# A change to a kernel

A Trainium2 kernel in raw Bass. Each change is traced through the code before it is run; then its result is given, and at the end why.

## The inputs

From the reference program:

~~~python
D_MODEL = 1024
BATCH = 1
SEQ = 1024
DEPTH = 2
DEC_BATCH = 8
DEC_SEQ = 4
PAST_LEN = 256
PAGE_SIZE = 128
N_A_LAYERS = DEPTH // 2
N_B_LAYERS = DEPTH - N_A_LAYERS
SGU_CHUNK = 128
SGU_GROUPS = 8
SGU_GROUP_DIM = D_MODEL // SGU_GROUPS
N_HEADS = 16
HEAD_DIM = D_MODEL // N_HEADS
SB_BLOCK = 128
SB_BIAS_INIT = -8.0
D_FF = ((8 * D_MODEL // 3 + 255) // 256) * 256
NORM_EPS = 1e-6
kernel_name = 'yoco_sgu_stickbreaking_decode_step'
_drawn_inputs = setup_inputs
def setup_inputs(seed: int = 0) -> dict:
    key = jax.random.key(seed)
    ks = jax.random.split(key, 24)
    n_pages = PAST_LEN // PAGE_SIZE
    n_used = DEC_BATCH * n_pages
    n_phys = (n_used * 5) // 4
    def w(k, shape, fan_in):
        return jax.random.normal(k, shape, jnp.float32) * (fan_in ** -0.5)
    def gain(k, shape):
        return 1.0 + 0.02 * jax.random.normal(k, shape, jnp.float32)
    perm = jax.random.permutation(ks[4], n_phys)[:n_used]
    page_table = perm.reshape(DEC_BATCH, n_pages).astype(jnp.int32)
    return {
        'x_prompt': jax.random.normal(ks[0], (BATCH, SEQ, D_MODEL), jnp.float32),
        'x_sample': jax.random.normal(ks[1], (DEC_BATCH, DEC_SEQ, D_MODEL), jnp.float32),
        'cache_k': jax.random.normal(ks[2], (n_phys, PAGE_SIZE, N_HEADS, HEAD_DIM), jnp.float32),
        'cache_v': jax.random.normal(ks[3], (n_phys, PAGE_SIZE, N_HEADS, HEAD_DIM), jnp.float32),
        'page_table': page_table,
        'norm_mix_g': gain(ks[5], (DEPTH, D_MODEL)),
        'a_w_in': w(ks[6], (N_A_LAYERS, D_MODEL, 2 * D_MODEL), D_MODEL),
        'a_v_g': gain(ks[7], (N_A_LAYERS, D_MODEL)),
        'a_ws': w(ks[8], (N_A_LAYERS, SGU_GROUPS, SGU_CHUNK, SGU_CHUNK), SGU_CHUNK),
        'a_bs': 1.0 + 0.02 * jax.random.normal(ks[9], (N_A_LAYERS, SGU_GROUPS, SGU_CHUNK), jnp.float32),
        'a_w_out': w(ks[10], (N_A_LAYERS, D_MODEL, D_MODEL), D_MODEL),
        'kv_norm_g': gain(ks[11], (D_MODEL,)),
        'w_k': w(ks[12], (D_MODEL, D_MODEL), D_MODEL),
        'w_v': w(ks[13], (D_MODEL, D_MODEL), D_MODEL),
        'b_w_q': w(ks[14], (N_B_LAYERS, D_MODEL, D_MODEL), D_MODEL),
        'b_sb_bias': SB_BIAS_INIT + 0.1 * jax.random.normal(ks[21], (N_B_LAYERS, N_HEADS), jnp.float32),
        'b_w_o': w(ks[15], (N_B_LAYERS, D_MODEL, D_MODEL), D_MODEL),
        'norm_ffn_g': gain(ks[16], (DEPTH, D_MODEL)),
        'w_gate': w(ks[17], (DEPTH, D_MODEL, D_FF), D_MODEL),
        'w_up': w(ks[18], (DEPTH, D_MODEL, D_FF), D_MODEL),
        'w_down': w(ks[19], (DEPTH, D_FF, D_MODEL), D_FF),
        'norm_final_g': gain(ks[20], (D_MODEL,)),
    }
def setup_inputs(seed=0):
    import zlib
    import numpy as np
    out = dict(_drawn_inputs(seed))
    spreads = {}
    factors = {'cache_k': 6.479,
     'cache_v': 5.131,
     'a_v_g': 8.328,
     'a_bs': 4.701,
     'kv_norm_g': 7.724,
     'b_w_q': 4.004,
     'b_sb_bias': 8.0,
     'norm_ffn_g': 3.193,
     'norm_final_g': 8.565}
    for name, (base, spread) in spreads.items():
        noise = np.random.default_rng([zlib.crc32(name.encode()), seed]).standard_normal(out[name].shape)
        drawn = base * np.exp(spread * noise) if base else spread * noise
        out[name] = __import__('jax').numpy.asarray(drawn.astype(out[name].dtype))
    for name, factor in factors.items():
        out[name] = (out[name] * factor).astype(out[name].dtype)
    return out
~~~

## The kernel

This version passes the check below. Parts that the changes do not touch are left out, as marked.

~~~python
from contextlib import ExitStack
import concourse.bass as bass
from concourse import mybir
P = 128
F32 = mybir.dt.float32
F32R = mybir.dt.float32r
BF16 = mybir.dt.bfloat16
I32 = mybir.dt.int32
ALU = mybir.AluOpType
ACT = mybir.ActivationFunctionType
D = 1024
KT = D // P
SEQ = 1024
DB, DL = 8, 4
RS = DB * DL
# ... lines 16 to 19 left out
HEADS, HD = 16, 64
PAIRS = HEADS // 2
# ... lines 22 to 24 left out
PAST, PAGE = 256, 128
PAGES = PAST // PAGE
EPS = 1e-6
TB = 512
# ... lines 29 to 93 left out
U_K = 6
O_ORDER = (3, 0, 1, 2, 4, 5, 6, 7)
PG = 4
Y_ROWS = (P, P, P, P, P, P, P, P, RS)
# ... lines 98 to 161 left out
SC = DB * 2 * DL
# ... lines 163 to 166 left out
def yoco_step(nc, x_prompt, x_sample, cache_k, cache_v, page_table, norm_mix_g, a_w_in, a_v_g, a_ws, a_bs, a_w_out,
# ... lines 168 to 171 left out
    with ExitStack() as ctx:
        def sb(name, shape, dt=F32, where=ctx):
            return where.enter_context(nc.sbuf_tensor(name, shape, dt))
        def sem(name):
            return ctx.enter_context(nc.semaphore(name))
# ... lines 177 to 185 left out
        with ExitStack() as in_h:
            kq = sb("kq", [P, 2, 4, SEQ], F32R, in_h)
            k_s = sb("k_s", [P, 2, RS], where=in_h)
# ... lines 189 to 202 left out
        ident = sb("ident", [P, P])
# ... lines 204 to 218 left out
        with ExitStack() as sgu:
# ... lines 220 to 222 left out
            with ExitStack() as load:
                x_in = sb("x_in", [P, RT, D], where=load)
                xs_in = sb("xs_in", [RS, D], where=load)
# ... lines 226 to 239 left out
        with ExitStack() as tail:
            v_row = sb("v_row", [P, RT + 1, P], where=tail)
            q_blk = sb("q_blk", [P, DB, 2 * DL], where=tail)
            s_wide = sb("s_wide", [P, 3 * SC + 32 - 2 * DL], where=tail)
            s_row = sb("s_row", [P, 2, P], where=tail)
            s_bias = sb("s_bias", [1, DB, 2, DL], where=tail)
            s_mask = sb("s_mask", [RS, DB, 2, DL], where=tail)
            page_ids = sb("page_ids", [1, DB * PAGES], I32, tail)
# ... lines 248 to 266 left out
        with ExitStack() as att:
# ... lines 268 to 272 left out
            staged = sb("staged", [P, 3, 3, P], where=att)
            k_row = sb("k_row", [P, 3, P], where=att)
            k_page = sb("k_page", [P, 2 * PG, P], where=att)
# ... lines 276 to 281 stand in the diff
        k_first, q_first = zb_flat[:, 0:R], zb_flat[:, R:2 * R]
        k_row_first = sp[:].rearrange("p n e t -> p (n e t)")[:, 0:(RT + 1) * P].rearrange("p (c m) -> p c m", m=P)
        o_t = scratch
# ... lines 285 to 313 left out
        o_dram = nc.dram_tensor("o_kept", (PAIRS - 1, P, R), F32, kind="Internal").ap()
        kept_hi = nc.dram_tensor("kept_hi", (NJ // 2, P, D), F32, kind="Internal").ap()
        kept_lo = nc.dram_tensor("kept_lo", (NJ // 2, P, D), F32, kind="Internal").ap()
        ys_row = r_row[0:RS, 0:D]
        ps = ctx.enter_context(nc.psum_tensor("ps", [P, 6, TB], F32))
        aux = ctx.enter_context(nc.psum_tensor("aux", [P, 2, TB], F32))
# ... lines 320 to 386 left out
        k_s_done = sem("k_s_done")
# ... lines 388 to 413 left out
        q_blk_zero = sem("q_blk_zero")
        q_blk_done = sem("q_blk_done")
# ... lines 416 to 421 stand in the diff
        s_spd = sem("s_spd")
        s_c = sem("s_c")
# ... lines 424 to 426 left out
        s_turned = sem("s_turned")
# ... lines 428 to 519 left out
        def _(sync):
# ... lines 521 to 545 left out
            for b in range(DB):
                sync.dma_start(ws_s[DL * b:DL * b + DL, :, DL * b:DL * b + DL],
                               ws_t[0:DL, :, 0:DL]).then_inc(ws_s_in, 16)
# ... lines 549 to 575 left out
            def store_part(j):
                at, half = j // 2, j % 2
                sync.wait_ge(pre_ready, j + 1)
                for kept, part in zip((kept_hi, kept_lo), pre_parts(j)[1:3]):
                    sync.dma_start(kept[at][:, half * HALF:half * HALF + HALF], as32(part)).then_inc(pre_out, 16)
# ... lines 581 to 673 left out
            def v_pages(p, used=None):
                for n in range(DB * PAGES):
                    load_page(cv2, p, n, v_page[:, n, :], vp_in, s_pv if n == 0 and used is not None else None, used)
            for rnd in range(2):
                k_pages(0, rnd)
            v_pages(0)
            def pair(p, c):
# ... lines 681 to 683 left out
                if not isinstance(p, int) or p > 0:
# ... lines 685 to 691 left out
                if isinstance(p, int) and p == PAIRS - 2:
# ... lines 693 to 697 left out
            for p in range(1, PAIRS - 1):
                pair(p, p % 2)
            sync.wait_ge(z_done, NS * (PAIRS - 1))
# ... lines 701 to 704 left out
            k_pages(PAIRS - 1, 2, aux_at(PAIRS - 1, ("p", 0), False) + 1)
            k_pages(PAIRS - 1, 3, aux_at(PAIRS - 1, ("p", 1), False) + 1)
# ... lines 707 to 715 left out
            slab(R_O + U_TILES[1], R_O + U_TILES[1], 1, chunk_done, 9 * (PAIRS - 1) + NC)
# ... lines 717 to 721 left out
            sync.dma_start(h[:, 1, :], h_dram[1]).then_inc(h_back[1], 16)
            sync.wait_ge(in_ready, 32 + 6)
# ... lines 724 to 730 stand in the diff
            sync.wait_ge(c_done, NS * PAIRS)
            unit_load(1, 0)
            sync.wait_ge(unit_done, 3 * NC)
            for n in (1, 2):
                for dst, kept in ((w_hi, kept_hi), (w_lo, kept_lo)):
                    src = kept[ds(kept_at(R_O + n), 1)].rearrange("o p d -> (o p) d")[:, U_K * P:]
                    at, w = (KT - U_K) * (n - 1) * P, (KT - U_K) * P
                    sync.dma_start(as32(dst[:, 0, at:at + w]), src).then_inc(slab_in[0], 16)
# ... lines 739 to 761 left out
        def _(pool):
            gp = nc.gpsimd
            gp.memset(ident[:], 0.0)
# ... lines 765 to 772 left out
            gp.affine_select(out=ident[:], in_=ident[:], pattern=[[-1, P]], compare_op=ALU.not_equal, fill=1.0,
# ... lines 774 to 779 left out
            gp.tensor_copy(ident_b[:], ident[:])
# ... lines 781 to 783 left out
            def split(q, step, i, par, gain, scaled):
                at = q + step * i
                half = at // 2 if isinstance(at, int) else q // 2 + (step // 2) * i
                pool.wait_ge(raw_in[par], 16 * (half + 1))
                if q >= 2:
                    f = FREED[q - 2]
                    pool.wait_ge(tile_done, f if isinstance(i, int) and i == 0
# ... lines 791 to 801 left out
                pool.wait_ge(w_hi_done, at + 1)
# ... lines 803 to 808 left out
            for n in range(2):
                pool.wait_ge(aux_out, X_WS + n + 1)
                part = ws_t[:, 4 * n:4 * n + 4, :]
# ... lines 812 to 890 left out
        def _(pe):
            mm = nc.tensor.matmul
# ... lines 893 to 923 left out
            def to_rows(src, x, par):
                for rnd in range(3):
                    aux_free(x + rnd)
                    bank = aux[:, (par + rnd) % 2, :]
                    if rnd < 2:
                        for c in range(4):
                            at = (4 * rnd + c) * P
# ... lines 931 to 936 left out
            nc.tensor.transpose(aux[:, 0, 0:7 * KT], gain_rows[:], ident[0:7 * KT, 0:7 * KT]).then_inc(aux_done, 1)
            for r in range(RT):
                pe.wait_ge(x_in_s[r], 16)
                for n in range(2):
                    x = X_ROWS + 2 * r + n
                    aux_free(x)
                    for c in range(4):
                        at = (4 * n + c) * P
# ... lines 945 to 992 left out
            pe.wait_ge(ws_s_in, 16 * DB)
# ... lines 994 to 1012 left out
            def turned_part(c, half, j):
# ... lines 1014 to 1019 left out
                rows = Y_ROWS[b]
# ... lines 1021 to 1043 left out
            def ffn(layer, event, t_before):
                t0 = T_FFN[layer]
                pairs = (ps[:, 0:2], ps[:, 2:4], ps[:, 4:6], aux[:, 0:2])
                def product(u, m, bank, fresh):
# ... lines 1048 to 1050 left out
                    for k in range(HK):
# ... lines 1052 to 1058 left out
                        for c in range(2):
                            for n, (w, x) in enumerate(((hi, x_hi), (hi, x_lo), (lo, x_hi))):
                                last = mm(pairs[bank][:, c, 0:QC], w[:, ks], x[:, k, c * QC:c * QC + QC],
                                          start=(fresh and k == 0 and n == 0), stop=(k == HK - 1 and n == 2),
                                          skip_group_check=True)
# ... lines 1064 to 1127 left out
                def down(i):
                    t = t0 + KT * i
                    for n in range(KT):
# ... lines 1131 to 1135 left out
                        for f in range(2):
# ... lines 1137 to 1141 left out
                            for c in range(NC):
                                for m, (w, x) in enumerate(((hi, hid_hi), (hi, hid_lo), (lo, hid_hi))):
                                    last = mm(out[:, c, 0:CH], w[:, ns], x[:, c * CH:c * CH + CH],
# ... lines 1145 to 1150 left out
                    last_sums(t0 + KT * (FP - 1))
            ffn(0, 2, T_WOUT)
            xb = aux[:, 0, :]
# ... lines 1154 to 1159 stand in the diff
                    pe.wait_ge(kq_ready, 6 * p + 6)
                if s > 0 or not isinstance(p, int) or p > 0:
                    pe.wait_ge(zb_done, NS * p + s)
                diag = P * j >= TB * b
                for m, (kn, qn) in enumerate(((K_HI, Q_HI), (K_HI, Q_LO), (K_LO, Q_HI))):
                    for e in range(2):
                        rows = slice(HD * e, HD * e + HD)
                        last = mm(ps[:, e, c0:TB], kq[rows, c, kn, P * j:P * j + P],
                                  kq[rows, c, qn, TB * b + c0:TB * b + TB],
                                  start=(m == 0), stop=(m == 2 and not diag), skip_group_check=True)
                if diag:
                    for e in range(2):
                        last = mm(ps[:, e, c0:c0 + P], ident_b[:], mask_b[:], start=False, stop=True,
                                  skip_group_check=True)
                last.then_inc(z_done, 1)
            def take_later(p, c, s):
# ... lines 1176 to 1178 left out
                if first and (s > 0 or not isinstance(p, int) or p > 0):
                    pe.wait_ge(t_done, NS * p + s)
                for x in range(2):
                    for e in range(2):
                        last = mm(ps[:, 2 + e, c0:TB], neg_tri_r[:], sp_parts[s % 2][:, x, e, c0:TB],
                                  start=(first and x == 0), stop=(x == 1), skip_group_check=True)
                last.then_inc(c_done, 1)
            def carry(p, c, s):
# ... lines 1187 to 1190 left out
                for x in range(2):
                    for e in range(2):
                        last = mm(ps[:, 2 + e, c0:TB], neg_rest_r[:], sp_parts[s % 2][:, x, e, c0:TB],
                                  start=False, stop=(x == 1), skip_group_check=True)
                last.then_inc(carry_done, 1)
            def values(p, c, s):
# ... lines 1197 to 1202 left out
                if first and (s > 0 or not isinstance(p, int) or p > 0):
                    pe.wait_ge(o_out, 2 * p + (1 - b))
                for x in range(2):
                    for e in range(2):
                        last = mm(ps[:, 4 + e, c0:TB], v_part[:, j, 2 * e:2 * e + 2, :].rearrange("p n d -> p (n d)"),
                                  a_part[:, x, e, c0:TB], start=(first and x == 0), stop=(j == 0 and x == 1),
                                  skip_group_check=True)
                last.then_inc(pv_done, 1)
            def turn_rows(bank, src, rnd):
                for n in range(3 if rnd < 2 else 2):
                    last = nc.tensor.transpose(bank[:, n * P:n * P + P], src[:, n * P:n * P + P], ident[:])
                if rnd == 2:
                    last = nc.tensor.transpose(bank[0:RS, 2 * P:3 * P], src[:, 2 * P:2 * P + RS], ident[:])
# ... lines 1216 to 1231 stand in the diff
                kind, r = item
                if at == 0 and (not isinstance(p, int) or p > 0):
                    pe.wait_ge(chunk_out, 9 * p)
                elif at == 0:
                    pe.wait_ge(aux_out, X_ATT)
                elif order[at - 1][0] == "c":
                    pe.wait_ge(chunk_out, 9 * p + order[at - 1][1] + 1)
                elif order[at - 1][0] == "u":
                    pe.wait_ge(unit_out, order[at - 1][1] + 1)
                else:
                    pe.wait_ge(aux_out, aux_at(p, order[at - 1], more) + 1)
                if kind == "c":
                    n, chunk = divmod(r, NC)
# ... lines 1245 to 1252 left out
                    for k in range(KT):
                        ks = slice(k * P, k * P + P)
                        for m, (w, x) in enumerate(((hi, in_hi), (hi, in_lo), (lo, in_hi))):
                            last = mm(xb[:, 0:CW[chunk]], w[:, ks], x[:, k, cols],
                                      start=(k == 0 and m == 0), stop=(k == KT - 1 and m == 2), skip_group_check=True)
                    last.then_inc(chunk_done, 1)
                elif kind == "u":
# ... lines 1260 to 1263 left out
                    for k in range(U_K):
                        ks = slice(k * P, k * P + P)
                        for m, (w, x) in enumerate(((hi, in_hi), (hi, in_lo), (lo, in_hi))):
                            last = mm(xb[:, 0:CH], w[:, ks], x[:, k, chunk * CH:chunk * CH + CH],
                                      start=(k == 0 and m == 0), stop=(k == U_K - 1 and m == 2), skip_group_check=True)
                    last.then_inc(unit_done, 1)
                elif kind == "p":
                    pe.wait_ge(kp_in[r % 2], 16 * PG * (2 * p + r // 2 + 1))
                    for i in range(PG):
                        last = nc.tensor.transpose(xb[:, i * P:i * P + P], k_page[:, PG * (r % 2) + i, :], ident[:])
# ... lines 1274 to 1277 left out
            def sample_start(p, c):
                pe.wait_ge(q_blk_done, 3 * p + 3)
                if not isinstance(p, int) or p > 0:
                    pe.wait_ge(s_out, p)
                mm(zs.rearrange("p (j n) -> p j n", j=3), neg_ones[0:1, :],
                   s_bias[:].rearrange("o b e l -> o (b e l)").unsqueeze(1).to_broadcast([1, 3, SC]),
                   start=True, stop=False, skip_group_check=True)
                mm(zs[0:RS, 2 * SC:3 * SC], ident[0:RS, 0:RS], s_mask[:].rearrange("p b e l -> p (b e l)"),
                   start=False, stop=False, skip_group_check=True)
            def sample_later(p, c):
                pe.wait_ge(s_spd, p + 1)
                mm(zs[:, 0:2 * SC], neg_tri[:], s_sp[:, 0:2, :].rearrange("p j n -> p (j n)"),
                   start=False, stop=False, skip_group_check=True)
                mm(zs[:, 0:SC], neg_ones[:], s_sp[:, 1, :], start=False, stop=False, skip_group_check=True)
                mm(zs[:, 0:2 * SC].rearrange("p (j n) -> p j n", j=2), neg_ones[0:RS, :],
                   s_sp[0:RS, 2:3, :].to_broadcast([RS, 2, SC]), start=False, stop=False, skip_group_check=True)
                mm(zs[0:RS, 2 * SC:3 * SC], neg_tri[0:RS, 0:RS], s_sp[0:RS, 2, :], start=False, stop=True,
                   skip_group_check=True).then_inc(s_c, 1)
            def sample_values(p, c, more):
                pe.wait_ge(s_ad, p + 1)
                pe.wait_ge(vp_in, 16 * DB * PAGES * (p + 1))
                pe.wait_ge(aux_out, aux_at(p, ("v", 2), more) + 1)
                for half in range(2):
                    for j in range(PAGES + 1):
                        for g in range(4):
                            b = 4 * half + g
                            last = mm(o_rows[32 * g:32 * g + 32, half, :],
                                      s_wide[:, j * SC + b * 2 * DL:j * SC + b * 2 * DL + 32],
                                      v_page[:, b * PAGES + j, :] if j < PAGES else v_row[:, RT, :],
                                      start=(half == 0 and j == 0), stop=(j == PAGES), skip_group_check=True)
                last.then_inc(s_pv, 1)
            def sample_turned(p, c):
                pe.wait_ge(s_rows, p + 1)
                for half in range(2):
                    last = nc.tensor.transpose(o_turned[:, half, :], s_row[:, half, :], ident[:])
                last.then_inc(s_turned, 1)
            def pair(p, c, past=True):
# ... lines 1315 to 1327 left out
                x_turn(p, c, ("c", 1), True)
                take_later(p, c, 0)
                scores(p, c, 2)
# ... lines 1331 to 1337 stand in the diff
                take_later(p, c, 1)
                x_turn(p, c, ("c", 2), True)
                values(p, c, 0)
# ... lines 1341 to 1343 left out
                sample_scores(p, c, 0)
                take_later(p, c, 2)
                x_turn(p, c, ("p", 2), True)
                sample_scores(p, c, 1)
# ... lines 1348 to 1360 left out
                sample_scores(p, c, 2)
                x_turn(p, c, ("k", 1), True)
                carry(p, c, 4)
                scores(p, c, 7)
                take_later(p, c, 5)
                sample_scores(p, c, 3)
# ... lines 1367 to 1372 stand in the diff
                x_turn(p, c, ("k", 2), True)
                scores(p, c, 9)
                carry(p, c, 6)
# ... lines 1376 to 1392 left out
            def last_pair(p, c):
# ... lines 1394 to 1402 left out
                values(q, o, 10)
                x_turn(p, c, ("c", 1), False)
                scores(p, c, 2)
# ... lines 1406 to 1412 stand in the diff
                sample_scores(p, c, 0)
                values(p, c, 0)
                x_turn(p, c, ("p", 1), False)
# ... lines 1416 to 1422 left out
                carry(p, c, 2)
                take_later(p, c, 3)
# ... lines 1425 to 1438 stand in the diff
                take_later(p, c, 5)
                sample_values(p, c, False)
# ... lines 1441 to 1472 left out
            def rows_of_first(x, src, ready):
                pe.wait_ge(tile_out, ready)
                for rnd in range(3):
                    aux_free(x + rnd)
                    turn_rows(aux[:, (x + rnd) % 2, :], src[:, CS[rnd]:CS[rnd] + CW[rnd]], rnd)
# ... lines 1478 to 1485 left out
            for p in range(1, PAIRS - 1):
                pair(p, p % 2)
            last_pair(PAIRS - 1, 1)
            pe.wait_ge(aux_out, X_NORM[4])
            pe.wait_ge(unit_out, NC * len(U_TILES))
            for i, n in enumerate(O_ORDER):
# ... lines 1492 to 1502 left out
                for k in range(first_k, KT):
                    if i == 0:
                        pe.wait_ge(in_ready, 32 + k + 1)
                    at = k if n not in (1, 2) else (KT - U_K) * (n - 1) + k - U_K
# ... lines 1507 to 1514 left out
        def _(act):
# ... lines 1516 to 1527 left out
            def rows_out(x, par, dst):
                for rnd in range(3):
                    act.wait_ge(aux_done, x + rnd + 1)
# ... lines 1531 to 1534 left out
                    else:
                        nc.scalar.copy(dst[0:RS, RT, :], bank[0:RS, 0:P]).then_inc(aux_out, 1)
            def high(src, slot_k, dst=in_hi, gain=None):
                if gain is None:
                    nc.scalar.copy(dst[:, slot_k, :], src).then_inc(hi_done, 1)
# ... lines 1540 to 1543 left out
            nc.scalar.copy(gains[:], aux[:, 0, 0:7 * KT]).then_inc(aux_out, 1)
# ... lines 1545 to 1551 left out
            fn(load_sq[0:RS, 0, 0:D], xs_in[:], ACT.Square, accum_out=r_col[0:RS, RT:RT + 1]).then_inc(x_sq, 1)
# ... lines 1553 to 1557 left out
            for n in range(2):
                act.wait_ge(aux_done, X_WS + n + 1)
                nc.scalar.copy(ws_t[:, 4 * n:4 * n + 4, :],
                               aux[:, (X_WS + n) % 2, :].rearrange("p (c m) -> p c m", c=4)).then_inc(aux_out, 1)
            for rnd in range(NC):
# ... lines 1563 to 1565 left out
                nc.scalar.mul(r_row[:, TB * rnd:TB * rnd + w], aux[:, x % 2, 0:w], -1.0).then_inc(aux_out, 1)
# ... lines 1567 to 1578 left out
            def v_rows_out(g, par, turn, done_t):
# ... lines 1580 to 1584 left out
                act.dma_start(sgu2[:, ds(g * P, P)], sgu_row[0:RS, par, RT, :]).then_inc(sgu_out[par], 16)
# ... lines 1586 to 1637 left out
            def part_high(layer, u, m):
# ... lines 1639 to 1648 left out
                nc.scalar.copy(hi, src).then_inc(part_hi, 1)
            def p1_copy(layer, u):
                dst = (t1_own[layer][:], s_sum(layer, 3, HK - 1))[u]
                act.wait_ge(mult_done, made(layer, u, 1))
                nc.scalar.copy(halved(dst), ps[:, 2 * u:2 * u + 2, 0:QC]).then_inc(p1_copied, 1)
            def p4_copy(layer, u):
# ... lines 1655 to 1658 left out
                nc.scalar.copy(halved(gate_of(1 + 2 * u)), src).then_inc(p4_copied, 1)
            def s_high(layer, x, j):
                act.wait_ge(s_step, s_step_at(layer, {1: "s1u", 2: "s2", 3: "s3", 4: "s4"}[x], j))
                src = s_sum(layer, 4 if x == 2 else x, j)
                nc.scalar.copy(s_parts(layer, x)[0][:, j, :], src).then_inc(s_hi_done, 1)
# ... lines 1664 to 1667 left out
            def hid_high(layer, i):
# ... lines 1669 to 1673 left out
                nc.scalar.copy(flat(S_HI[layer][:, 2 + i % 2]), hid_stage(layer, i)).then_inc(hid_hi_done, 1)
            def wd_high(layer, i):
# ... lines 1676 to 1683 left out
                nc.scalar.copy(wd_parts(layer, i, 1)[0], raws[1]).then_inc(wd_hi_done, 1)
            parted(0, 8, G_FFN0, T_WOUT)
            def y_parts():
                def part_squared(c, half, j):
                    a, b = y_part(c, half, j), Y_BLOCKS[c][j]
                    rows = Y_ROWS[b]
# ... lines 1690 to 1692 left out
                    fn(y_sq[0:rows, a % 2, :], aux[0:rows, a % 2, :], ACT.Square,
                       accum_out=y_sum[0:rows, half, b:b + 1]).then_inc(y_squared, 1)
                def root(c, at, rows, n):
                    act.wait_ge(r_summed, n)
                    fn(r_col[0:rows, at], r_col[0:rows, at], ACT.Sqrt, bias=eps[0:rows, 0:1], scale=1.0 / D).then_inc(r_root, 1)
# ... lines 1698 to 1768 left out
            xb = aux[:, 0, :]
            zs = aux[:, 1, 0:3 * SC]
            def biased(p, c, s):
                b, j, c0 = STEPS[s]
                act.wait_ge(z_done, NS * p + s + 1)
                if s >= 3 or not isinstance(p, int) or p > 0:
# ... lines 1775 to 1779 left out
            def weights(p, c, s):
# ... lines 1781 to 1783 left out
                if s >= 1 or not isinstance(p, int) or p > 0:
# ... lines 1785 to 1797 left out
            def rows_copied(bank, rnd, dst, x):
                act.wait_ge(aux_done, x + 1)
                if rnd < 2:
                    nc.scalar.copy(dst, bank[:, 0:3 * P].rearrange("p (c m) -> p c m", c=3)).then_inc(aux_out, 1)
                else:
                    nc.scalar.copy(dst[:, 0:2, :], bank[:, 0:2 * P].rearrange("p (c m) -> p c m", c=2))
                    nc.scalar.copy(dst[0:RS, 2, :], bank[0:RS, 2 * P:3 * P]).then_inc(aux_out, 1)
            def k_high(p, c, r):
                n, chunk = divmod(r, NC)
                act.wait_ge(chunk_out, 9 * p + NC + r + 1)
                if not isinstance(p, int) or p > 0:
                    act.wait_ge(z_done, NS * p)
                nc.scalar.copy(kq[:, 1 - c, (K_HI, Q_HI)[n], CS[chunk]:CS[chunk] + CP[chunk]],
                               staged[:, chunk].rearrange("p c m -> p (c m)")[:, 0:CP[chunk]]).then_inc(kq_hi, 1)
            def turned(p, c, item, more):
                kind, r = item
                x = aux_at(p, item, more)
# ... lines 1815 to 1820 stand in the diff
                    act.wait_ge(k_out, 32 + 64 * p + 16 * r)
                    rows_copied(xb, r, k_row[:], x)
                    act.wait_ge(aux_out, x + 1)
                    act.dma_start(rows_of(kp2[3 * P * r:min(SEQ, 3 * P * r + 3 * P), ds((p + 1) * P, P)]),
                                  k_row[:, 0:3 if r < 2 else 2, :]).then_inc(k_out, 16)
                    if r == 2:
                        act.dma_start(ks2[:, ds((p + 1) * P, P)], k_row[0:RS, 2, :]).then_inc(k_out, 16)
                elif kind == "v":
                    if r == V_CHUNKS[0] and (not isinstance(p, int) or p > 0):
# ... lines 1830 to 1836 left out
            def write_rows(p, src, to_prompt, to_sample, written):
                act.dma_start(rows_of(to_prompt[:, ds(p * P, P)]), src[:, 0:RT, :]).then_inc(written, 16)
                act.dma_start(to_sample[:, ds(p * P, P)], src[0:RS, RT, :]).then_inc(written, 16)
            def v_high(p, part, more):
                j0, j1 = V_PARTS[part]
                used = max(s for s in range(NS) if j0 <= STEPS[s][1] < j1)
                if not isinstance(p, int) or p > 0:
                    act.wait_ge(pv_done, NS * (p - 1) + used + 1)
                act.wait_ge(aux_out, aux_at(p, ("v", V_CHUNKS[part]), more) + 1)
                nc.scalar.copy(v_part[:, j0:j1, 0:4:3, :], v_row[:, j0:j1, :].rearrange("p c (e d) -> p c e d", e=2))\
                    .then_inc(v_hi_done, 1)
            def crossed(p, b):
                act.wait_ge(pv_done, NS * p + LAST[b] + 1)
                if b == 1 and isinstance(p, int) and p == PAIRS - 1:
                    act.wait_ge(in_ready, 32 + PAIRS - 1)
                elif b == 1 and (not isinstance(p, int) or p > 0):
                    act.wait_ge(o_kept, 16 * p)
# ... lines 1854 to 1859 stand in the diff
                act.wait_ge(s_e, p + 1)
                fn(s_fn, s_fn, ACT.Ln, bias=1.0).then_inc(s_l, 1)
            def sample_weights(p):
                act.wait_ge(s_c, p + 1)
                fn(s_a.rearrange("p j n -> p (j n)"), zs, ACT.Exp).then_inc(s_ad, 1)
            def sample_rows(p):
                act.wait_ge(s_pv, p + 1)
                nc.scalar.copy(s_row[:], aux[:, 1, 2 * P:4 * P].rearrange("p (h d) -> p h d", h=2)).then_inc(s_rows, 1)
            def o_high(n):
                if n < PAIRS - 2:
                    act.wait_ge(o_in[n % 3], 16 * (n // 3 + 1))
                else:
                    act.wait_ge(o_out, 2 * (PAIRS - 1))
                    act.wait_ge(s_out, PAIRS - 1)
                act.wait_ge(chunk_done, 9 * (PAIRS - 1) + NC)
                high(o_back[:, n % 3, :] if n < PAIRS - 2 else o_t[:], n)
            def pair(p, c, past=True):
# ... lines 1877 to 1903 left out
                turned(p, c, ("v", 0), True)
                log_part(p, c, 3)
                turned(p, c, ("p", 2), True)
# ... lines 1907 to 1912 stand in the diff
                turned(p, c, ("k", 0), True)
                biased(p, c, 5)
                weights(p, c, 3)
# ... lines 1916 to 1922 left out
                log_part(p, c, 6)
                biased(p, c, 7)
# ... lines 1925 to 1930 stand in the diff
                weights(p, c, 6)
                exp_part(p, c, 8)
# ... lines 1933 to 1953 left out
            def last_pair(p, c):
# ... lines 1955 to 1986 left out
                log_part(p, c, 4)
                biased(p, c, 5)
                weights(p, c, 3)
# ... lines 1990 to 1999 stand in the diff
                exp_part(p, c, 6)
                v_high(p, 2, False)
                sample_weights(p)
# ... lines 2003 to 2029 left out
            def split_first(t, n, src):
                act.wait_ge(tile_out, T_KQV + t + 1)
                nc.scalar.copy(kq[:, 0, n, :], src[:, 0:SEQ]).then_inc(kq_hi, 3)
# ... lines 2033 to 2035 left out
            for rnd in range(3):
                rows_copied(aux[:, (X_KV + rnd) % 2, :], rnd, k_row_first[:, 3 * rnd:3 * rnd + 3, :], X_KV + rnd)
# ... lines 2038 to 2043 left out
            for p in range(1, PAIRS - 1):
                pair(p, p % 2)
            last_pair(PAIRS - 1, 1)
            act.wait_ge(o_out, 2 * PAIRS)
            act.wait_ge(s_out, PAIRS)
            high(o_t[:], KT - 1)
            act.wait_ge(k_out, 32 + 64 * (PAIRS - 1))
            act.wait_ge(v_out, 32 * PAIRS)
# ... lines 2052 to 2054 left out
        def _(dve):
# ... lines 2056 to 2082 left out
            for r in range(RT):
                for n in range(2):
                    x = X_ROWS + 2 * r + n
                    dve.wait_ge(aux_done, x + 1)
                    vec.tensor_copy(h[:, 4 * n:4 * n + 4, r * P:r * P + P],
                                    aux[:, x % 2, :].rearrange("p (c m) -> p c m", c=4)).then_inc(aux_out, 1)
# ... lines 2089 to 2098 left out
            for c in range(RT + 1):
                vec.tensor_scalar(x_diag[:, c, :], ident[:], r_col[:, c:c + 1], None, ALU.mult).then_inc(diag_done, 1)
# ... lines 2101 to 2115 left out
            def gated(g, par, t, tpar):
# ... lines 2117 to 2123 left out
                vec.tensor_tensor(vg[:, SEQ:R].rearrange("p (b t) -> p b t", t=DL),
                                  s[:, SEQ:R].rearrange("p (b t) -> p b t", t=DL),
                                  bg[:, :, 0:DL].to_broadcast([P, DB, DL]), ALU.add).then_inc(tile_out, 1)
# ... lines 2127 to 2152 left out
            def y_parts():
# ... lines 2154 to 2158 left out
                def part_copied(c, half, j):
                    a, b = y_part(c, half, j), Y_BLOCKS[c][j]
                    rows, cols = Y_ROWS[b], slice(4 * P * half, 4 * P * half + 4 * P)
# ... lines 2162 to 2165 left out
                    vec.tensor_tensor(dst, aux[0:rows, a % 2, :], y_gain[0:rows, cols], ALU.mult).then_inc(y_copied, 1)
                def row_sums(at, rows, part):
                    dve.wait_ge(y_squared, part + 1)
                    vec.tensor_tensor(r_col[0:rows, at], y_sum[0:rows, 0, at], y_sum[0:rows, 1, at], ALU.add)\
                        .then_inc(r_summed, 1)
                def inverse(at, rows, n):
                    dve.wait_ge(r_root, n)
                    vec.reciprocal(r_col[0:rows, at], r_col[0:rows, at]).then_inc(r_inverse, 1)
# ... lines 2174 to 2189 left out
                vec.tensor_scalar(ys_row, ys_row, r_col[0:RS, 8:9], None, ALU.mult).then_inc(y_dve, 1)
# ... lines 2191 to 2507 left out
            zs = aux[:, 1, 0:3 * SC]
# ... lines 2509 to 2548 left out
            def chunk_evicted(p, c, r, more):
# ... lines 2550 to 2554 left out
                elif n == 1:
# ... lines 2556 to 2562 left out
                vec.tensor_tensor(dst, aux[:, 0, 0:w], r_row[:, CS[chunk]:CS[chunk] + w], ALU.mult).then_inc(chunk_out, 1)
            def k_low(p, c, r):
                n, chunk = divmod(r, NC)
# ... lines 2566 to 2568 left out
                if chunk == 2:
                    if n == 0:
                        vec.tensor_copy(k_s[:, 1 - c, :], src[:, 2 * P:2 * P + RS]).then_inc(k_s_done, 1)
                    else:
                        vec.tensor_copy(q_s[:], src[:, 2 * P:2 * P + RS])
                vec.tensor_tensor(kq[:, 1 - c, (K_LO, Q_LO)[n], cols], src[:, 0:CP[chunk]],
                                  as32(kq[:, 1 - c, (K_HI, Q_HI)[n], cols]), ALU.subtract).then_inc(kq_ready, 1)
            def v_low(p, part):
                j0, j1 = V_PARTS[part]
                dve.wait_ge(v_hi_done, 3 * p + part + 1)
                vec.tensor_tensor(v_part[:, j0:j1, 1:3, :], v_row[:, j0:j1, :].rearrange("p c (e d) -> p c e d", e=2),
                                  as32(v_part[:, j0:j1, 0:4:3, :]), ALU.subtract).then_inc(v_ready, 1)
            def out(p, b):
                dve.wait_ge(o_crossed, 2 * p + 2 - b)
                for e in range(2):
                    rows, cols = slice(HD * e, HD * e + HD), slice(TB * b, TB * b + TB)
                    last = vec.tensor_tensor(o_t[rows, cols], ps[rows, 4 + e, :], o_t[rows, cols], ALU.add)
                last.then_inc(o_out, 1)
            def sample_out(p):
                dve.wait_ge(s_turned, p + 1)
                for e in range(2):
                    rows = slice(HD * e, HD * e + HD)
                    src = aux[rows, 1, 0:2 * P].rearrange("p (b c) -> p b c", b=DB)
                    last = vec.tensor_copy(o_t[rows, SEQ:R].rearrange("p (b l) -> p b l", b=DB),
                                           src[:, :, DL * e:DL * e + DL])
                last.then_inc(s_out, 1)
            def o_low(n):
                low(32 + n, o_back[:, n % 3, :] if n < PAIRS - 2 else o_t[:], n)
            def unit_added(a):
# ... lines 2598 to 2600 left out
                dve.wait_ge(unit_done, a + 1)
                vec.tensor_tensor(h[:, n, cols], h[:, n, cols], aux[:, 0, 0:CH], ALU.add).then_inc(unit_out, 1)
            def pair_bias_in(p, c):
# ... lines 2604 to 2610 stand in the diff
                                      q_s[rows, :].rearrange("p (b l) -> p b l", b=DB), HD ** -0.5, None, ALU.mult)\
                        .then_inc(q_blk_done, 1)
# ... lines 2613 to 2619 stand in the diff
                vec.tensor_tensor(s_sp.rearrange("p j n -> p (j n)"), zs, s_fn.rearrange("p j n -> p (j n)"), ALU.max)\
                    .then_inc(s_spd, 1)
            def pair(p, c, past=True):
# ... lines 2623 to 2676 left out
                softplus_high(p, c, 5)
                capped(p, c, 6)
                softplus_low(p, c, 5)
# ... lines 2680 to 2692 stand in the diff
                softplus_high(p, c, 7)
                a_low(p, c, 6)
# ... lines 2695 to 2842 left out
            vec.tensor_copy(k_s[:, 0, :], k_first[:, SEQ:R]).then_inc(k_s_done, 1)
# ... lines 2844 to 2847 left out
            vec.memset(q_blk[:], 0.0).then_inc(q_blk_zero, 1)
# ... lines 2849 to 2854 left out
            dve.wait_ge(k_out, 32 + 64 * (PAIRS - 1))
            dve.wait_ge(v_out, 32 * PAIRS)
# ... lines 2857 to 2878 left out
~~~

## The check

Each version is built for the chip and then run in the instruction-level simulator with its race detector on. The run must end, and the outputs must be finite and agree with the reference within bounds. A version can fail by a data race, a semaphore race, a deadlock, NaN or inf, wrong values, a read of memory that it has not written, or a refusal by the build. The simulator fills memory that was never written with NaN and refuses most reads of bytes that still belong to an earlier tile. The race detector takes semaphore waits and drains, with what follows from them, as order. Queue order serves between TensorE's matmuls and transposes, except in the row-tile case below; on another engine it does not order a compute instruction's write after an earlier compute instruction's read, whatever the distance. It also counts as data races, when nothing orders them, two engines on one PSUM bank and 32-partition quadrant, reads included; two matmuls from different row tiles of one tiling mode into one bank and quadrant; and two Pool instructions in which different Q7 cores both read or both write the same 16 partitions, the cores being counted from each operand's start partition. A wait on an engine's compute instruction covers its earlier compute instructions. Most reads of SBUF or PSUM bytes last written under another tensor's name are refused, padding included.

## Change 1, to the kernel above

~~~diff
--- before.py
+++ after.py
@@ -276,6 +276,7 @@
             k_page_t = sb("k_page_t", [P, 2, PG, P], where=att)
             v_page = sb("v_page", [P, DB * PAGES, P], where=att)
         sp_parts = (sp_part, sp_part_odd)
+        z_late = k_page_t[:, 0, 0:2, :]
         s_fn = s_wide[:, 0:3 * SC].rearrange("p (j n) -> p j n", j=3)
         s_sp = s_a = s_fn
         zb_flat = zb[:].rearrange("p n e t -> p (n e t)")
@@ -416,6 +417,8 @@
         kp_in = [sem("kp_in0"), sem("kp_in1")]
         vp_in = sem("vp_in")
         s_scored = sem("s_scored")
+        z_rows_in = sem("z_rows_in")
+        s_summed = sem("s_summed")
         s_e = sem("s_e")
         s_m = sem("s_m")
         s_l = sem("s_l")
@@ -724,7 +727,7 @@
             sync.dma_start(h[:, 2, :], h_dram[2]).then_inc(h_back[2], 16)
             slab(R_O + U_TILES[2], R_O + U_TILES[2], 0, unit_done, NC)
             sync.wait_ge(z_done, NS * PAIRS)
-            sync.wait_ge(s_scored, 4 * PAIRS)
+            sync.wait_ge(s_summed, PAIRS)
             for n in range(3, KT):
                 sync.dma_start(h[:, n, :], h_dram[n]).then_inc(h_back[n], 16)
             slab(R_O + 3, R_O + 3, 1, unit_done, 2 * NC)
@@ -1154,6 +1157,7 @@
             zs = aux[:, 1, 0:3 * SC]
             o_rows = aux[:, 1, 2 * P:4 * P].rearrange("p (h d) -> p h d", h=2)
             o_turned = aux[:, 1, 0:2 * P].rearrange("p (h r) -> p h r", h=2)
+            z_turned = aux[:, 1, 2 * P:4 * P].rearrange("p (h k) -> p h k", h=2)
             def scores(p, c, s):
                 b, j, c0 = STEPS[s]
                 if s == 0:
@@ -1216,16 +1220,29 @@
                 last.then_inc(aux_done, 1)
             def sample_scores(p, c, rnd):
                 pe.wait_ge(aux_out, aux_at(p, ("p", rnd), not isinstance(p, int) or p < PAIRS - 1) + 1)
+                if rnd == 0:
+                    pe.wait_ge(q_blk_done, 3 * p + 3)
+                elif rnd == 2:
+                    pe.wait_ge(z_rows_in, 2 * p + 1)
                 for i in range(PG):
-                    b, j = divmod(PG * rnd + i, PAGES)
-                    at = j * SC + b * 2 * DL
-                    last = mm(zs[:, at:at + 2 * DL], k_page_t[:, rnd % 2, i, :], q_blk[:, b, :],
-                              start=False, stop=False, skip_group_check=True)
-                if rnd == 3:
-                    pe.wait_ge(k_s_done, p + 1)
-                    last = mm(zs[0:RS, 2 * SC:3 * SC], k_s[:, c, :], q_blk[:].rearrange("p b l -> p (b l)"),
-                              start=False, stop=False, skip_group_check=True)
+                    b = (PG * rnd + i) // PAGES
+                    wide = min(4, DB - b)
+                    last = mm(z_turned[32 * i:32 * i + 2 * DL * wide, rnd % 2, :],
+                              q_blk[:, b:b + wide, :].rearrange("p b l -> p (b l)"),
+                              k_page_t[:, rnd % 2, i, :], start=True, stop=True, skip_group_check=True)
                 last.then_inc(s_scored, 1)
+            def sample_summed(p, c):
+                sample_start(p, c)
+                pe.wait_ge(z_rows_in, 2 * p + 2)
+                picked = ident[:].rearrange("p (m j x) -> p j m x", m=2, j=PAGES)[:, :, :, 0:2 * DL]
+                z_at = zs[:, 0:2 * SC].rearrange("p (j m l) -> p j m l", j=PAGES, l=2 * DL)
+                for rnd in range(4):
+                    rows = s_row if rnd < 2 else z_late
+                    mm(z_at[:, :, 2 * rnd:2 * rnd + 2, :], rows[:, rnd % 2, :], picked,
+                       start=False, stop=False, skip_group_check=True)
+                pe.wait_ge(k_s_done, p + 1)
+                mm(zs[0:RS, 2 * SC:3 * SC], k_s[:, c, :], q_blk[:].rearrange("p b l -> p (b l)"),
+                   start=False, stop=False, skip_group_check=True).then_inc(s_summed, 1)
             def x_turn(p, c, item, more):
                 order = X_ORDER if more else X_LAST
                 at = order.index(item)
@@ -1331,7 +1348,6 @@
                 if past:
                     values(q, o, 11)
                 x_turn(p, c, ("p", 1), True)
-                sample_start(p, c)
                 carry(p, c, 0)
                 x_turn(p, c, ("v", 1), True)
                 scores(p, c, 3)
@@ -1367,6 +1383,7 @@
                 values(p, c, 4)
                 carry(p, c, 5)
                 x_turn(p, c, ("c", 5), True)
+                sample_summed(p, c)
                 scores(p, c, 8)
                 take_later(p, c, 6)
                 values(p, c, 5)
@@ -1406,7 +1423,6 @@
                 values(q, o, 11)
                 take_later(p, c, 0)
                 x_turn(p, c, ("v", 1), False)
-                sample_start(p, c)
                 scores(p, c, 3)
                 carry(p, c, 0)
                 take_later(p, c, 1)
@@ -1425,14 +1441,15 @@
                 x_turn(p, c, ("p", 3), False)
                 values(p, c, 2)
                 sample_scores(p, c, 1)
-                sample_scores(p, c, 2)
                 carry(p, c, 3)
                 scores(p, c, 6)
                 values(p, c, 3)
+                sample_scores(p, c, 2)
                 take_later(p, c, 4)
                 sample_scores(p, c, 3)
                 scores(p, c, 7)
                 x_turn(p, c, ("v", 0), False)
+                sample_summed(p, c)
                 carry(p, c, 4)
                 x_turn(p, c, ("u", 0), False)
                 sample_later(p, c)
@@ -1815,6 +1832,8 @@
                 if kind == "p":
                     if r >= 2 or not isinstance(p, int) or p > 0:
                         act.wait_ge(s_scored, 4 * p + r - 1)
+                    if r == 0 and (not isinstance(p, int) or p > 0):
+                        act.wait_ge(s_summed, p)
                     act.wait_ge(aux_done, x + 1)
                     nc.scalar.copy(k_page_t[:, r % 2], xb.rearrange("p (c m) -> p c m", c=4)).then_inc(aux_out, 1)
                 elif kind == "k":
@@ -1854,6 +1873,12 @@
                 cols = slice(TB * b, TB * b + TB)
                 nc.scalar.copy(o_t[0:HD, cols], ps[HD:P, 4, :])
                 nc.scalar.copy(o_t[HD:P, cols], ps[0:HD, 5, :]).then_inc(o_crossed, 1)
+            def z_rows_out(p, part):
+                act.wait_ge(s_scored, 4 * p + 2 * part + 2)
+                if part == 0 and p > 0:
+                    act.wait_ge(s_turned, p)
+                nc.scalar.copy(s_row[:] if part == 0 else z_late,
+                               aux[:, 1, 2 * P:4 * P].rearrange("p (h k) -> p h k", h=2)).then_inc(z_rows_in, 1)
             def sample_log(p):
                 act.wait_ge(s_m, p + 1)
                 fn(s_fn, s_fn, ACT.Exp).then_inc(s_e, 1)
@@ -1907,6 +1932,7 @@
                 biased(p, c, 4)
                 weights(p, c, 2)
                 exp_part(p, c, 4)
+                z_rows_out(p, 0)
                 log_part(p, c, 4)
                 v_high(p, 2, True)
                 k_high(p, c, 0)
@@ -1925,6 +1951,7 @@
                 weights(p, c, 5)
                 k_high(p, c, 1)
                 exp_part(p, c, 7)
+                z_rows_out(p, 1)
                 log_part(p, c, 7)
                 biased(p, c, 8)
                 turned(p, c, ("k", 2), True)
@@ -1990,10 +2017,12 @@
                 o_high(3)
                 o_high(4)
                 turned(p, c, ("p", 3), False)
+                z_rows_out(p, 0)
                 biased(p, c, 6)
                 exp_part(p, c, 5)
                 o_high(5)
                 log_part(p, c, 5)
+                z_rows_out(p, 1)
                 turned(p, c, ("v", 0), False)
                 sample_log(p)
                 weights(p, c, 4)
@@ -2604,7 +2633,7 @@
                 vec.tensor_copy(pair_bias[:, c, :], head_bias[:, ds(2 * p, 2)]).then_inc(bias_done, 1)
             def q_block(p):
                 if not isinstance(p, int) or p > 0:
-                    dve.wait_ge(s_scored, 4 * p)
+                    dve.wait_ge(s_summed, p)
                 for e in range(2):
                     rows = slice(HD * e, HD * e + HD)
                     vec.tensor_scalar(q_blk[rows, :, DL * e:DL * e + DL],
@@ -2613,7 +2642,7 @@
                 vec.tensor_scalar(s_bias[:], head_bias[0:1, ds(2 * p, 2)].unsqueeze(1).unsqueeze(3)
                                   .to_broadcast([1, DB, 2, DL]), -1.0, None, ALU.mult).then_inc(q_blk_done, 1)
             def sample_capped(p):
-                dve.wait_ge(s_scored, 4 * p + 4)
+                dve.wait_ge(s_summed, p + 1)
                 vec.tensor_scalar(s_fn.rearrange("p j n -> p (j n)"), zs, SP_CAP, None, ALU.min).then_inc(s_m, 1)
             def sample_softplus(p):
                 dve.wait_ge(s_l, p + 1)
@@ -2680,13 +2709,13 @@
                 a_low(p, c, 4)
                 logits(p, c, 5)
                 softplus(p, c, 6)
-                sample_capped(p)
                 softplus_high(p, c, 6)
                 capped(p, c, 7)
                 softplus_low(p, c, 6)
                 a_low(p, c, 5)
                 chunk_evicted(p, c, 5, True)
                 logits(p, c, 6)
+                sample_capped(p)
                 softplus(p, c, 7)
                 k_low(p, c, 0)
                 capped(p, c, 8)
~~~

### Trace

1. The hunks, in the diff's order.
- `z_late` is a view of `k_page_t[:, 0, 0:2, :]`.
- Semaphores `z_rows_in` and `s_summed` are added.
- The sync wait before the `h[:, n, :]` loads becomes `s_summed >= PAIRS`.
- `z_turned` is `aux` bank 1, columns 256:512.
- `sample_scores` writes `z_turned`, and `sample_summed` rebuilds `zs`.
- `sample_start` leaves its early place in `pair` and `last_pair` and runs inside `sample_summed`.
- In `last_pair`, `sample_scores(p, c, 2)` moves behind `values(p, c, 3)`.
- ScalarE: `turned("p", 0)` also waits on `s_summed`, and `z_rows_out` is added, twice per pair.
- VectorE: `q_block` and `sample_capped` wait on `s_summed`, and `sample_capped` moves later in `pair`.

2. Shapes of `sample_scores`.
- rnd 0: b = 0, 0, 1, 1 and wide 4, so each output is 32 rows at 32*i.
- rnd 2: b = 4, 4, 5, 5 and wide 4, 4, 3, 3.
- rnd 3: b = 6, 6, 7, 7 and wide 2, 2, 1, 1.
- The stationary operand is [128, 8*wide], the moving one [128, 128], and the output starts at 0/32/64/96. These are legal column tiles over all contraction rows.
- Are the rows that rnd 2 and 3 skip ever unwritten? Half 0 was filled in full by rnd 0 and half 1 by rnd 1, so the copied rows are finite.

3. Does `picked` select the right rows? Column m*64 + j*32 + x of `ident` picks row 32*(2m+j) + x. Page 4*rnd + 2m + j is batch 2*rnd + m, page j, and x < 8 takes that batch's own query columns. The output `z_at[:, :, 2*rnd:2*rnd+2, :]` has the same [128, 2, 2, 8] shape. The arithmetic agrees.

4. Accumulation bits. Each `sample_scores` matmul uses `start=True`, which clears bits of bank 1 in its quadrant. `sample_start` now follows all four rounds and opens `zs` itself with `start=True` on 128 partitions. The later additions have `start=False` and no `start=True` comes between in `sample_summed`. The partial sums survive.

5. Storage of the copied rows. Part 0 goes to `s_row` after `s_turned >= p`, so the previous pair's transposes have read it. Part 1 goes to `k_page_t` slot 0 after `s_scored >= 4p+4`, so rounds 0 and 2 have read that slot. The next `turned("p", 0)` waits `s_summed >= p`, which covers the reads of `z_late`. The name is a view of the same tensor, so no foreign-name read occurs.

6. Part 0 against PE in bank 1. ScalarE reads after `s_scored >= 4p+2`. PE's next bank 1 write in the printed lines is `sample_scores(p, c, 2)`, which waits `z_rows_in >= 2p+1`. For p=0 these are 2 and 1, for p=3 they are 14 and 7. That side is closed.

7. Part 1 against PE in bank 1. ScalarE waits `s_scored >= 4p+4`, then copies `aux[:, 1, 2 * P:4 * P]`. PE's next bank 1 instruction is in `sample_summed`, whose first line is `sample_start(p, c)`. The wait `pe.wait_ge(z_rows_in, 2 * p + 2)` stands after that call. Inside `sample_start` the waits are `q_blk_done >= 3p+3`, already met by round 0, and `s_out >= p`, the previous pair's output. Then `mm(zs..., start=True)` writes bank 1 on all four quadrants. For p=0 nothing in `sample_start` requires `z_rows_in` to reach 2.

8. Does something between round 3 and `sample_summed` order them indirectly? In `pair`, the printed PE items before it are `values(4)`, `carry(5)` and `x_turn("c", 5)`. These need step 4's weights, step 5's softplus parts and `logits(5)`, and eviction of the item ahead of c5. ScalarE reaches `z_rows_out(p, 1)` only behind `weights(5)`, `k_high(1)` and `exp_part(7)`. On VectorE, `a_low(4)`, the softplus work of step 5 and `logits(5)` precede `capped(7)`, so those results do not follow the copy. The ScalarE rotation printed after the copy is `turned("k", 2)`, which PE issues after `sample_summed`. The left-out PE lines cannot be read, but the dependencies of the printed calls name no ScalarE work past the copy.

9. `last_pair`: round 3, `scores(7)`, `x_turn("v", 0)`, then `sample_summed`. The ScalarE copy stands before `turned("v", 0)`, but PE's `x_turn("v", 0)` produces the input of that rotation and does not wait for it. `scores(7)` needs `zb_done` from `biased(6)`, which stands ahead of the copy. The same gap shows.

10. Disjoint columns do not help: zs is 0:192 and the read is 256:512 of one bank. The Trainium skill's PSUM page says a TensorE write and a ScalarE read collide by bank and quadrant, whatever the bytes.

11. Removed early `sample_start`: its `s_out >= p` wait also kept bank 1 from being written while `sample_out(p-1)` reads it. Round 0 now waits `q_blk_done >= 3p+3`. Whether `sample_out(p-1)` precedes `q_block(p)` on VectorE is in left-out lines, so this stays open.

12. Deadlock? ScalarE stops at part 0 until round 1. In `pair` PE reaches it through `take_later(2)` and `x_turn("p", 2)`, and `turned("p", 2)` precedes part 0 on ScalarE. Part 1 needs round 3, behind `scores(7)` and `take_later(5)`, whose ScalarE inputs come earlier in its queue. In `last_pair`, round 3 needs `values(3)` and `take_later(4)`, and `weights(3)` and `log_part(4)` are already issued. No cycle appears. VectorE's `sample_capped` moved behind `logits(6)`, after the inputs PE needs to reach `sample_summed`.

13. Weighing: arithmetic and storage close. The `z_rows_in >= 2p+2` wait comes after the bank has already been opened by `sample_start`, so a ScalarE read and a TensorE write of bank 1 are unordered from the first pair. The forecast is a data race of the PSUM bank kind.

Verdict before the run: it fails with a data race (chance of passing: 8 in 100).

### Result

The version failed with a data race.

~~~text
PsumBankConflict: PSUM bank conflict (core 0): Activation READ(aux) and the earlier PE WRITE(aux) both use PSUM bank 7, partitions 0-31, and nothing orders them: the earlier instruction is PE instruction #7720 and engine Activation is only synchronized with PE instructions through #7691.
Prior Instruction I-14835 :  PE Matmult wait:S[q_blk_done]>=3 out=[dt.float32@aux_set+512:[[1024, 128], [1, 192]]] in=[dt.float32@s_bias_set:[[64, 1], [0, 3], [1, 64]], dt.float32@neg_ones_set:[[128, 1], [1, 128]]] start_tensor_calc=True stop_tensor_calc=False tile_size=(32, 128) tile_position=(0, 0) 
Current Instruction I-26912 : ACT TensorCopy wait:S[s_scored]>=4 out=[dt.float32@k_page_t_set:[[1024, 128], [1, 256]]] in=[dt.float32@aux_set+768:[[1024, 128], [1, 256]]]  update:S[z_rows_in]++1
~~~

## Trying a fix

Step 7 found this. The PE matmul on s_bias after q_blk_done>=3 is sample_start's first; the Activation read after s_scored>=4 is part 1's copy at p=0. The z_rows_in wait must precede sample_start. Step 11's s_out wait has slipped likewise behind the bank writes and returns in round 0.

~~~diff
--- before.py
+++ after.py
@@ -1222,4 +1222,6 @@
                 pe.wait_ge(aux_out, aux_at(p, ("p", rnd), not isinstance(p, int) or p < PAIRS - 1) + 1)
                 if rnd == 0:
+                    if not isinstance(p, int) or p > 0:
+                        pe.wait_ge(s_out, p)
                     pe.wait_ge(q_blk_done, 3 * p + 3)
                 elif rnd == 2:
@@ -1233,6 +1235,6 @@
                 last.then_inc(s_scored, 1)
             def sample_summed(p, c):
+                pe.wait_ge(z_rows_in, 2 * p + 2)
                 sample_start(p, c)
-                pe.wait_ge(z_rows_in, 2 * p + 2)
                 picked = ident[:].rearrange("p (m j x) -> p j m x", m=2, j=PAGES)[:, :, :, 0:2 * DL]
                 z_at = zs[:, 0:2 * SC].rearrange("p (j m l) -> p j m l", j=PAGES, l=2 * DL)
~~~

The second copy completes before any matmul reopens bank 1, and round 0 follows the previous pair's sample_out. No semaphore is raised between the wait's old and new places, and the s_out wait formerly stood even earlier, so neither should add a deadlock. What remains is a hidden fault: where sample_capped stands in last_pair and sample_log in pair is left out, and either might wait in a circle now that s_m depends on s_summed. A pass is likelier. Chance of passing: 73 in 100.

The patched version passed the check.

The run confirms that moving the `z_rows_in` wait clears the reported race; the patched version was not run on a chip. That hunk cures the fault, the copies and `sample_summed` all kept. No run tested the `s_out` hunk alone, and its need is a guess at left-out lines: step 11 left open where `sample_out` stands. Since `sample_out` reads bank 1 and round 0 writes it on all four quadrants, that wait is either needed or already implied by other waits.

## Why change 1 failed

The deciding rule is from the check and the Trainium skill's PSUM page: two engines on one bank and 32-partition quadrant need an order, disjoint columns included. Before the change, `sample_start` came ahead of its pair's scores and ScalarE made no copy of them, so the opening matmul had no such reader. On a chip an overlap raises `PSUM_COLLISION` and can give the ScalarE read wrong data; not run.

The trace in hindsight. The forecast was right, by the real cause. Step 7 decided it and step 10 gave the bank rule; both hold. Steps 8 and 11 rest partly on left-out lines: step 8 on the item ahead of `("c", 5)` in `X_ORDER`, step 11 on where `sample_out` stands against `q_block`. The message settles step 8 for p=0: nothing ordered the two. It does not settle step 11, and the patched version restores an `s_out` wait there, so its pass leaves open whether that wait was needed. The patched version ends, which agrees with step 12. The gap of step 9 in `last_pair` is likely, not named by the message; the moved wait covers it as well, since both callers use `sample_summed`.

To carry over. When a change adds a copy by another engine out of a PSUM bank that TensorE reopens, check that a wait, direct or through other waits, orders that copy before the first matmul of any helper that next writes a quadrant of the bank that the copy reads, even at other columns.
